# A change to a kernel

A Trainium2 kernel in raw Bass. Each change is traced through the code before it is run; then its result is given, and at the end why.

## The inputs

From the reference program:

~~~python
D_MODEL = 2048
BATCH = 1
SEQ = 256
DEPTH = 1
DEC_BATCH = 8
DEC_SEQ = 4
PAST_LEN = 1024
PAGE_SIZE = 128
HEAD_DIM = 64
MIX_A = D_MODEL // 2
H_A = MIX_A // HEAD_DIM
DIL_GROUPS = ((128, 1), (512, 4), (2048, 16))
WIN_MAX = 2048
N_BUCKETS = 32
MAX_DISTANCE = 2048
MIX_B = D_MODEL - MIX_A
H_B = 4
DV_B = MIX_B // H_B
DK_B = DV_B // 2
KEY_B = H_B * DK_B
GATE_RANK = 16
GATE_TAU = 16.0
GLA_CHUNK = 16
D_FF = ((8 * D_MODEL // 3 + 255) // 256) * 256
CONV_W = 3
EPS = 1e-6
ATTN_SCALE = HEAD_DIM ** -0.5
SPLIT_SIZES = (MIX_A, MIX_A, MIX_A, KEY_B, KEY_B, MIX_B, MIX_B, GATE_RANK)
IN_COLS = sum(SPLIT_SIZES)
kernel_name = 'hybrid_dilated_gla_convffn_step'
_drawn_inputs = setup_inputs
def setup_inputs(seed: int = 0) -> dict:
    key = jax.random.key(seed)
    ks = jax.random.split(key, 25)
    nrm = lambda i, shape, scale: scale * jax.random.normal(ks[i], shape, jnp.float32)
    gain = lambda i, shape: 1.0 + nrm(i, shape, 0.05)
    wbuf = min(WIN_MAX, PAST_LEN)
    return {
        'x_prompt': nrm(0, (BATCH, SEQ, D_MODEL), 1.0),
        'x_sample': nrm(1, (DEC_BATCH, DEC_SEQ, D_MODEL), 1.0),
        'cache_k_win': nrm(2, (DEPTH, DEC_BATCH, wbuf, H_A, HEAD_DIM), 1.0),
        'cache_v_win': nrm(3, (DEPTH, DEC_BATCH, wbuf, H_A, HEAD_DIM), 1.0),
        'state_gla': nrm(4, (DEPTH, DEC_BATCH, H_B, DK_B, DV_B), 1.0),
        'state_conv': nrm(5, (DEPTH, DEC_BATCH, CONV_W - 1, D_FF), 1.0),
        'c_prompt': nrm(6, (BATCH, D_MODEL), 1.0),
        'c_sample': nrm(7, (DEC_BATCH, D_MODEL), 1.0),
        'rel_bias': nrm(8, (N_BUCKETS, H_A), 0.5),
        'norm1_g': gain(9, (DEPTH, D_MODEL)),
        'norm2_g': gain(10, (DEPTH, D_MODEL)),
        'w_ada': nrm(11, (DEPTH, D_MODEL, 6 * D_MODEL), 0.5 * D_MODEL ** -0.5),
        'b_ada': nrm(12, (DEPTH, 6 * D_MODEL), 0.02),
        'w_in': nrm(13, (DEPTH, D_MODEL, IN_COLS), D_MODEL ** -0.5),
        'q_norm_g': gain(14, (DEPTH, HEAD_DIM)),
        'k_norm_g': gain(15, (DEPTH, HEAD_DIM)),
        'w_gate2': nrm(16, (DEPTH, GATE_RANK, KEY_B), GATE_RANK ** -0.5),
        'b_gate2': nrm(17, (DEPTH, KEY_B), 0.1),
        'a_out_g': gain(18, (DEPTH, HEAD_DIM)),
        'gla_out_g': gain(19, (DEPTH, DV_B)),
        'w_out': nrm(20, (DEPTH, D_MODEL, D_MODEL), D_MODEL ** -0.5),
        'w_up': nrm(21, (DEPTH, D_MODEL, 2 * D_FF), D_MODEL ** -0.5),
        'conv_w': nrm(22, (DEPTH, CONV_W, D_FF), CONV_W ** -0.5),
        'conv_b': nrm(23, (DEPTH, D_FF), 0.02),
        'w_down': nrm(24, (DEPTH, D_FF, D_MODEL), D_FF ** -0.5),
    }
def setup_inputs(seed=0):
    import zlib
    import numpy as np
    out = dict(_drawn_inputs(seed))
    spreads = {}
    factors = {'q_norm_g': 5.875, 'a_out_g': 5.344, 'gla_out_g': 8.0, 'conv_b': 27.297}
    for name, (base, spread) in spreads.items():
        noise = np.random.default_rng([zlib.crc32(name.encode()), seed]).standard_normal(out[name].shape)
        drawn = base * np.exp(spread * noise) if base else spread * noise
        out[name] = __import__('jax').numpy.asarray(drawn.astype(out[name].dtype))
    for name, factor in factors.items():
        out[name] = (out[name] * factor).astype(out[name].dtype)
    return out
~~~

## The kernel

This version passes the check below. Parts that the changes do not touch are left out, as marked.

~~~python
import math
from contextlib import ExitStack
import concourse.bass as bass
import numpy as np
from concourse import mybir
F32 = mybir.dt.float32
F32R = mybir.dt.float32r
ACT = mybir.ActivationFunctionType
ALU = mybir.AluOpType
AX_X = mybir.AxisListType.X
P = 128
D = 2048
SEQ = 256
NB, TS = 8, 4
NS = NB * TS
# ... lines 16 to 26 left out
NC9 = 1 + NB
# ... lines 28 to 52 left out
def constants():
# ... lines 54 to 68 left out
    add("own_batch", np.tile((a[:, None] // TS == np.arange(NB)[None]).astype(np.float32), (P // NS, 1)))
# ... lines 70 to 81 left out
    for g in range(NB // 2):
# ... lines 83 to 87 left out
class Steps:
    def __init__(self, sem, *names):
        self.sem, self.names, self.at = sem, names, 0
    def step(self, name):
        assert self.names[self.at] == name, (self.names[self.at], name)
        self.at = (self.at + 1) % len(self.names)
        return self.sem, 1
    def upto(self, name, turn=0):
        return self.sem, (turn + 1) * len(self.names) + self.names.index(name) + 1
def build(nc, a, o, bias_rows):
    ctx = ExitStack()
    with ctx:
        def sb(name, shape):
            return ctx.enter_context(nc.sbuf_tensor(name, shape, F32))
        def sem(name):
# ... lines 103 to 110 left out
        with ExitStack() as parts:
            parts.enter_context(nc.sbuf_tensor("before_kdm", [P, 40 * TOK], F32))
            kdm = sbr("kdm", [P, NB * P], parts)[:, :]
# ... lines 114 to 200 left out
        qe_own = qe_wide.rearrange("p (b c) -> p b c", b=NB)[:, :, 0:TS]
# ... lines 202 to 210 left out
        GW = 2 + SEQ + NB * 6
# ... lines 212 to 219 left out
        full = [sem(f"slot_full{s}") for s in range(SLOTS)]
        far_in = [sem(f"far_rows_in{s}") for s in range(SLOTS)]
        raw_used = sem("raw_slabs_used")
        gate_in = [sem(f"gate_slab_in{s}") for s in range(4)]
        lead_in = [sem(f"lead_slab_in{s}") for s in range(2)]
        first_in = [sem(f"first_slab_in{s}") for s in range(4)]
        fill_c = sem("condition_zeroed")
        first_row_out, second_row_out, third_row_out, last_shown, y_end_out = (
            sem(n) for n in ("last_first_rows", "last_second_rows", "last_third_rows", "last_prompt_tiles",
                             "last_y_rows_out"))
        last_vals_in = sem("last_values_in")
        vals_in = [sem(f"values_in{u}") for u in range(4)]
        hi_done = sem("chunks_hi")
        lo_done = sem("chunks_lo")
        used = sem("chunks_used")
        tile_a, tile_v = sem("first_tiles_kept"), sem("second_tiles_kept")
        act_hi, act_lo = sem("act_hi"), sem("act_lo")
        x_in = [sem(f"x_half_in{n}") for n in range(2)]
        con_in, c_in, vec_in, rel_in, temp_in, wglr_in, wg2_in, vrow_in = (
            sem(n) for n in ("con_in", "c_in", "vec_in", "rel_in", "temp_in", "wglr_in", "wg2_in",
                             "vrow_in"))
        btab_out = sem("bias_table_out")
        biasp_in = [sem(f"bias_pair_in{j}") for j in range(2)]
        pool_turns, row_turns, copy_turns = sem("pool_turns"), sem("row_turns"), sem("copy_turns")
        k_out, v_out = sem("k_rows_out"), sem("v_rows_out")
        stp_out = sem("prompt_state_out")
        conv_out = sem("conv_rows_out")
        y_out = sem("y_rows_out")
        kv_stored, conv_stored = (sem(f"{n}_stored") for n in ("kv_rows", "conv_rows"))
        s0_in, s0_out = sem("state_in"), sem("state_out")
        hist_in = [sem(f"history_in{j}") for j in range(2)]
        st = lambda name, *names: Steps(sem(name), *names)
        PT_ = st("prep_tensor", *(f"x{k}" for k in range(6)), "c", "x6", "x7", "vectors",
                 *(f"x{k}" for k in range(8, KD)), "bias_p", "bias_s")
        PV_ = st("prep_vector", *(f"x{k}" for k in range(6)), "c", "x6", "x7", "vectors",
                 *(f"x{k}" for k in range(8, KD)), "zero_rel", "rel_rows", "bias_p",
                 "bias_s0", "bias_s")
        PA_ = st("prep_scalar", "silu_c")
        NT = [st("norm1_tensor", "roots"), st("norm2_tensor", *(f"s{n}" for n in range(8)))]
        NA = [st("norm1_scalar", *(f"q{n}" for n in range(6)), "ln", "rs"),
              st("norm2_scalar", *(f"q{n}" for n in range(8)), "ln", "rs")]
        NM = [st("norm1_mean", "zero", "sum", "ms", "diag", "rs"), st("norm2_mean", "ms")]
        NX = st("norm2_scaled", *(f"x{n}" for n in range(8)))
        NP = st("norm1_rooted", *(f"t{j}" for j in range(4)))
        NH = [st("norm1_upper", "h0", "h1", "h2", "h3"), st("norm2_upper", "hs", "h0", "h1", "h2", "h3")]
        NG = [st("norm1_groups", "m", "s", "r0", "r1", "r2", "r3"), st("norm2_groups", "m", "s", "t0", "t1", "t2", "t3")]
        NS_ = [st("norm1_scale", "scale"), st("norm2_scale", "scale")]
        NL = [st("norm1_lower", "l0", "l1", "l2", "l3"), st("norm2_lower", "l0", "l1", "l2", "l3")]
        CV = st("prep_split_vector", "glr_lo")
        CA = st("prep_split_scalar", "glr_hi")
        AT = st("ada_tensor", "turn_a", "turn_b")
        AA = st("ada_scalar", "rows_a", "rows_b")
        AV = st("ada_vector", "mod")
        GT = st("glr_tensor", "done")
        GA = st("glr_scalar", "rows")
        TS_ = st("pair_sums", "sums")
        TT = st("pair_tensor", "kv_rows", "scores", "probT", "out")
        TO = st("pair_output", "out")
        TQ = st("pair_squares", "squares")
# ... lines 279 to 286 stand in the diff
        SK = [st(f"sample_key_copies{e}", *(f"k{n}" for n in range(e, 16, 2))) for e in range(2)]
        SA = st("sample_scalar", "exp", "probT", "orow")
        BT = st("late_ada_tensor", "turn0", "turn1")
        BS = st("late_ada_scalar", "rows0", "rows1")
        BV = st("late_ada_vector", "mod0", "mod1")
        RT = st("gla_tensor", "z", "vrows", "att_s", *(f"att{i}" for i in range(4)), "kdrows",
                *(f"att{i}" for i in range(4, 8)), "state", "os_rows", "o", "states0", "states1", "sum")
        RV = st("gla_vector", "z", "la", "cum", "rb", "dq", "dd", "zero_att", "qp", "qe", "ke", "kd",
                *(f"ki{i}" for i in range(4)), "kdr", "v_lo", *(f"ki{i}" for i in range(4, 8)), "att", "att_s", "kd_hi", "kd_lo", "kdm",
                "state0", "state1")
        RN = st("gla_output", "ms", "o0", "o1")
        RG = st("gla_gated", "o")
        RA = st("gla_scalar", "abs", "exp", "ln", "eq", "eqs", "eks", "ekd", "ekds", "dec", "vrows",
                *(f"ki{i}" for i in range(8)), "stp", "os_rows", "sq", "lnr", "rs")
        RS = st("gla_gates", "r0", "r1")
        OT = st("onorm_tensor", "sums0", "sums1")
        OA = st("onorm_scalar", "gla_hi", "sq0", "sq1", "ln0", "ln1", "rs0", "rs1", "hi0", "hi1")
        OV = st("onorm_vector", "gla_lo", "ms0", "ms1", "done0", "done1", "lo0", "lo1")
        UV = st("out_vector", *(x for n in range(4) for x in (f"s{n}", f"u{n}")))
        FT = st("up_tensor", "hist", "rows")
        FV = st("up_vector", "hist", "a0", "b0", "conv0", "act0", "a1", "b1", "conv1", "last", "act1")
        FA = st("up_scalar", "g0", "silu0", "g1", "silu1", "rows")
        FZ = st("first_fills", "keep", "zero_qd", "zero")
        DT = st("down_tensor", "t0", "t1", "t2")
        DV_ = st("down_vector", "s0", "u0", "s1", "u1")
        DA = st("down_scalar", "r0", "r1", "r2")
        SL_IN, SL_SAMP, SL_OUT, SL_UP, SL_DOWN = 32, 128, 144, 176, 264
        CH_IN, CH_OUT, CH_UP, CH_DOWN = 0, 96, 128, 304
        RAW_ADA2, RAW_OUT, RAW_END = 32, 80, 96
        LEAD = 2
        w_ada = a["w_ada"][0].rearrange("(k p) c -> p k c", p=P)
        w_in = a["w_in"][0].rearrange("(k p) c -> p k c", p=P)
        w_out = a["w_out"][0].rearrange("(k p) c -> p k c", p=P)
        w_up = a["w_up"][0].rearrange("(k p) c -> p k c", p=P)
        w_down = a["w_down"][0].rearrange("(k p) c -> p k c", p=P)
        valsf = vals[:, :, :].rearrange("p u c -> p (u c)")
        first_rows = [valsf[:, 2048 * u:2048 * u + 2048].rearrange("p (k c) -> p k c", k=4) for u in range(4)]
        def slab(s, k, c):
# ... lines 325 to 345 left out
            return 25 + n
        def head_at(h):
            return 28 + 8 * h
        def pair_at(p):
            return 63 + 4 * p
        def early_banks(j):
            return (2, 4) if j % 2 else (0, 1)
        def bank_of(n, t):
            return (2 * n + t) % 3
        LAST = pair_at(PAIRS - 1) + 6
        EVEN_LESS = 112
        LESS = (EVEN_LESS, 16, EVEN_LESS, 16)
        def in_slab(w):
            return 2 * (w % 2), 16 * (w // 2) + 32
        def in_chunk_of(store, j):
            if j < SPLIT:
                return store[:, :, 256 * (j % 2):256 * (j % 2) + 256]
            return store[:, 4 * (j % 2):4 * (j % 2) + 4, :]
        def out_chunk(m):
            return (m // 2 % 2, 2 - m // 4 * 2 + m % 2) if m < 8 else (m // 4, m % 4)
        def out_end(n):
            return (6, 8)[n] if n < 2 else 4 * n + 4
        def out_slab(w):
            t = SL_OUT + 2 * w
            return t % SLOTS, t // SLOTS * 16 + 16 - EVEN_LESS
        ADA_AT = [0, 1, 1, 2, 3, 3, 4, 5] + [6 + 7 * s // 8 for s in range(8)] + [13 + 7 * s // 8 for s in range(8)]
        LATE_AT = [22 + r // 2 * 3 for r in range(48)]
        def late_slab(r):
            return 1 + 2 * (r % 2), 16 * (r // 2) + 16 * 8
        def ada_home(s):
            if s < 8:
                return s // 4, (0, 2, 1, 3, 0, 1, 2, 3)[s], 16
            a = s - 8
            return (0, 1 + 2 * (a % 2), 32 + 16 * (a // 4)) if a % 4 < 2 else (2, a % 2, 16 + 16 * (a // 4))
        def gate_home(q):
            if 2 <= q < 6:
                return False, 1 + 2 * (q % 2), SL_OUT // SLOTS * 16 + (q // 2) * 16 - 16
            l = q + 1 if q < 2 else (q - 6) % 4
# ... lines 384 to 389 stand in the diff
        def head_pair(i, j):
            return 4 * (j // 2) + 2 * (i % 2) + j % 2
        HALF_KEYS = (CK + NS) // 2
        def states(b):
            return ps[:, 4 + 3 * (b % 4 // 2), DV * (b % 2):DV * (b % 2) + DV]
        block = ctx.enter_context(nc.Block())
        @block.sync
        def _(sp):
            def ada_load(s):
                i, at = s // 8, 512 * (s // 8) + D * (s // 4 % 2)
                place, slot, _ = ada_home(s)
                dst = slab(slot, 4, 512) if place == 0 else (first_rows, lead_rows)[place - 1][slot]
                sp.dma_start(dst, w_ada[:, 4 * (s % 4):4 * (s % 4) + 4, at:at + 512]
                             ).then_inc((full, first_in, lead_in)[place][slot], 16)
            def half_load(w, s, column, slot):
                sp.dma_start(slab(slot, 8, 256), w[:, 8 * (s % 2):8 * (s % 2) + 8, bass.ds(column, 256)]
                             ).then_inc(full[slot], 16)
            def half_loads(w, columns, chunks, which=range(8)):
                for s in which:
                    sp.wait_ge(lo_done, chunks + 2 * s - 6)
                    half_load(w, s, columns[s // 2], s % SLOTS)
            def in_load(w):
                if w < 2:
                    sp.wait_ge(raw_used, w + 1)
                else:
                    sp.wait_ge(lo_done, CH_IN + 2 * w - 2)
                slot = in_slab(w)[0]
                if w < SPLIT // 2:
                    c, e = w // 4, w % 4 * 2
                    sp.dma_start(slab(slot, 4, 512), w_in[:, 4 * c:4 * c + 4, P * UNITS[e]:P * UNITS[e] + 512]
                                 ).then_inc(full[slot], 16)
                else:
                    half_load(w_in, w % 2, P * UNITS[w // 2], slot)
            def out_half(w):
                n, c = out_chunk(2 * w)
                if w >= 2:
                    sp.wait_ge(lo_done, CH_OUT + 2 * w - 2)
                half_load(w_out, c // 2, 256 * n, out_slab(w)[0])
# ... lines 428 to 461 left out
            def cache_rows(g, u, half, values):
                cache = a["cache_v_win" if values else "cache_k_win"][0]
                batch = bass.ds(g * 2 + u // 2, 1)
                rows = cache[batch, :, :, :].rearrange("a s h d -> (a s) (h d)")[:, 512 * half:512 * half + 512]
# ... lines 466 to 471 left out
            def key_loads(g, us):
                for u in us:
                    sp.wait_ge(*ST.upto(f"k{8 * (1 - u % 2) + 5 + u // 2 * 2}", g - 1))
# ... lines 475 to 505 left out
            with sp.Fori(1, NB // 2 - 1) as g:
# ... lines 507 to 511 left out
            value_loads(NB // 2 - 1)
            sp.wait_ge(*ST.upto("k15", 3))
# ... lines 514 to 647 left out
        def _(pe):
            mm, turn = nc.tensor.matmul, nc.tensor.transpose
            for s_ in (PT_, *NT, AT, BT, GT, TS_, TT, ST, SO, RT, OT, FT, DT):
                pe.sem_inc(s_.sem, len(s_.names))
# ... lines 652 to 708 left out
            def early_slab(s):
                i, half = s // 8, s // 4 % 2
                if i and s % 4 == 0:
                    pe.wait_ge(*AA.upto("rows_b" if half else "rows_a", i - 1))
                place, slot, landed = ada_home(s)
                pe.wait_ge((full, first_in, lead_in)[place][slot], landed)
                ada_slab(7 if half else 3, s, slab(slot, 4, 512) if place == 0 else (first_rows, lead_rows)[place - 1][slot])
            def early_turn(i, half):
                pe.wait_ge(*AA.upto("rows_b" if half else "rows_a", i))
                if half == 0:
                    pe.wait_ge(*AV.upto("mod", i - 1))
                ada_turn(6 if half else 5).then_inc(*AT.step("turn_b" if half else "turn_a"))
# ... lines 721 to 780 left out
            def in_chunk(j):
# ... lines 782 to 795 left out
                elif c == 0:
# ... lines 797 to 822 left out
            def new_states(b0):
                for b in range(b0, b0 + 4):
# ... lines 825 to 830 left out
            def head(h, r):
# ... lines 832 to 857 left out
                if r == 5:
# ... lines 859 to 865 left out
                    for b in range(NB):
# ... lines 867 to 894 left out
            def pair(p, r):
# ... lines 896 to 901 left out
                if r == 2:
# ... lines 903 to 917 left out
                    last.then_inc(*TT.step("scores"))
# ... lines 919 to 926 left out
                    if p + 1 < PAIRS:
                        pe.wait_ge(*TV.upto("ms", p + 1))
                    for t in range(2):
                        for e in range(2):
                            h = slice(HD * e, HD * e + HD)
                            last = mm(ps[h, 4, P * t:SEQ], vrows[:, t, h], probT[:, e, SEQ * t:SEQ + P * t],
                                      start=(t == 0), stop=(t == 1))
                    last.then_inc(*TT.step("out"))
            pe.wait_ge(*PV_.upto("bias_s"))
            pe.wait_ge(*NM[0].upto("ms"))
            for j in range(LAST):
                if j < CH_OUT:
                    in_chunk(j)
                if j == 24:
                    gate_rank()
                if j - 1 in ADA_AT[3::4]:
                    half = ADA_AT[3::4].index(j - 1)
                    early_turn(1 + half // 2, half % 2)
                if j - 1 in LATE_AT[3::4]:
                    late_turn(LATE_AT.index(j - 1) // 4)
                for s in range(24):
                    if ADA_AT[s] == j:
                        early_slab(8 + s)
                for r in range(48):
                    if LATE_AT[r] == j:
                        late_ada(r)
                for h in range(H_B):
                    head(h, j - head_at(h))
                for p in range(PAIRS):
                    pair(p, j - pair_at(p))
            pe.wait_ge(*TO.upto("out", PAIRS - 1))
            def key_turns(g, n):
                i, j, u, m = key_tile(n)
                if j % 2 == 0 and i % 2 == 0:
                    pe.wait_ge(far_in[u], g * 16 + 16)
                    pe.wait_ge(full[u], g * 16 + (SL_SAMP // SLOTS * 16 + 16 - LESS[u]))
                pe.wait_ge(*SK[n % 2].upto(f"k{(n - 2) % 16}", g if n >= 2 else g - 1))
# ... lines 964 to 970 stand in the diff
                    pe.wait_ge(*SV.upto("biased", g - 1))
                if half == 0:
                    for e in range(2):
                        pe.wait_ge(*SK[e].upto(f"k{4 * j + 2 + e}", g))
                cols = slice(HALF_KEYS * half, HALF_KEYS * half + HALF_KEYS)
                for i in range(4):
# ... lines 977 to 990 stand in the diff
                for t in range(KT):
                    turn(ps[:, 6 + t // 4, P * (t % 4):P * (t % 4) + P], sc[:, P * t:P * t + P], ident)
                turn(ps[0:NS, 7, P:2 * P], sc[:, CK:CK + NS], ident).then_inc(*SO.step("probT"))
            def values(g):
                pe.wait_ge(*SA.upto("probT", g))
                pe.wait_ge(vrow_in, 16)
                for u in range(4):
                    pe.wait_ge(vals_in[u], g * 32 + 32)
                for t in range(KT):
                    if t == 3:
                        pe.wait_ge(last_vals_in, g * 64 + 64)
                    for i in range(4):
                        rows, b, at = slice(32 * i, 32 * i + 32), i // 2, 512 * t + 256 * (i % 2)
                        last = mm(ps[rows, 7, :], sT[:, t, rows], vals[:, 2 * b:2 * b + 2, at:at + 256],
                                  start=(t == 0), stop=False)
                    if t == 2:
                        last.then_inc(*SO.step("v0"))
                new = vrow_s.rearrange("p (h c) -> p h c", h=2)
                for i in range(4):
                    rows, at = slice(32 * i, 32 * i + 32), 256 * (i % 2)
                    last = mm(ps[rows, 7, :], sT[0:NS, KT, rows], new[:, :, at:at + 256], start=False, stop=True)
                last.then_inc(*SO.step("v"))
            def output(g):
                pe.wait_ge(*SA.upto("orow", g))
# ... lines 1015 to 1034 stand in the diff
            probabilities(NB // 2 - 1)
            idle_products(0, 2)
            values(NB // 2 - 1)
            idle_products(0, 1)
            output(NB // 2 - 1)
            idle_products(0, 6)
            pe.wait_ge(*SV.upto("out", 3))
            def head_sums(n):
                pe.wait_ge(*OA.upto(f"sq{n}"))
                if n:
                    pe.wait_ge(*OV.upto("ms0"))
                for k in range(4):
                    last = mm(ps[:, 4 + k, 0:TOK], halves, proj[:, 8 + 4 * n + k, :], start=True, stop=True)
                last.then_inc(*OT.step(f"sums{n}"))
            def out_product(m):
                n, c = out_chunk(m)
                j = CH_OUT + m
                pe.wait_ge(lo_done, j + 1)
                if m == 0:
                    pe.wait_ge(*OV.upto("gla_lo"))
                if m in (4, 5):
                    pe.wait_ge(*OV.upto(f"lo{m - 4}"))
                if n >= 2 and c == 0:
                    pe.wait_ge(*UV.upto(f"u{(n - 2) % 4}", (n - 2) // 4))
                first, last_c = (2, 1) if n < 2 else (0, 3)
                for k in range(4):
                    for t in range(2):
                        w = slice(256 * k + P * t, 256 * k + P * t + P)
                        last = three(ps[:, 2 * (n % 2) + t, 0:TOK], whi[:, j % BUFS, w], wlo[:, j % BUFS, w],
                                     hhi[:, 4 * c + k, :], hlo[:, 4 * c + k, :], c == first and k == 0,
                                     c == last_c and k == 3)
                last.then_inc(used, 1)
            head_sums(0)
            for m in range(32):
                if m == 2:
                    pe.wait_ge(*BS.upto(*late("rows", 12)))
                out_product(m)
                if m == 0:
# ... lines 1073 to 1171 left out
        def _(act):
# ... lines 1173 to 1175 left out
            for s_ in (PA_, *NA, *NH, CA, AA, BS, GA, TA, SA, SK[0], RA, RS, OA, FA, DA):
                act.sem_inc(s_.sem, len(s_.names))
# ... lines 1178 to 1239 left out
            def ada_rows(i, half):
                act.wait_ge(raw_used, 8 * i + 4 * half + 4)
                act.wait_ge(*AT.upto("turn_a" if half else "turn_b", i - 1 + half))
                f(mrow[:, :], ps[:, 7 if half else 3, :], ACT.Copy).then_inc(*AA.step("rows_b" if half else "rows_a"))
# ... lines 1244 to 1340 left out
                            part = prob[:, e, P * q:P * q + P * (q + 1)]
                            c = 2 * e + q
                            last = f(part, part, ACT.Exp, bias=stat[:, c:c + 1], accum_out=stat[:, 4 + c:5 + c])
                    last.then_inc(*TA.step("exp"))
                if r == 5:
                    act.wait_ge(*TT.upto("probT", p))
                    act.wait_ge(*TT.upto("out", p - 1))
                    f(probT, ps[:, 6:8, 0:384], ACT.Copy).then_inc(*TA.step("probT"))
            for j in range(1, LAST):
                if j <= 8:
                    early_copy(j - 1)
                if j > SPLIT and j % 4 == 0 and j <= CH_OUT:
                    tile_copy(j // 4 - 1)
                if j + 3 < CH_OUT:
                    in_hi(j + 3)
                for a_ in range(4, 24):
                    if ADA_AT[a_ - 4] == j - 1:
                        lead_load(a_)
                for r in range(48):
                    if (LATE_AT[r - 2] if r >= 2 else ADA_AT[20 + r]) == j - 1:
                        late_load(r)
                if j == 20:
                    act.wait_ge(wglr_in, 16)
                    f(ghi[:, :, :], wglr, ACT.Copy).then_inc(*CA.step("glr_hi"))
                if j == 25:
                    act.wait_ge(*GT.upto("done"))
                    f(glrT, ps[0:RANK, 5, 0:TOK], ACT.Copy).then_inc(*GA.step("rows"))
                if j - 1 in ADA_AT[3::4]:
                    half = ADA_AT[3::4].index(j - 1)
                    ada_rows(1 + half // 2, half % 2)
                if j - 2 in ADA_AT[7::8]:
                    norm_hi(1 + ADA_AT[7::8].index(j - 2))
                if j - 1 in LATE_AT[3::4]:
                    late_rows(LATE_AT.index(j - 1) // 4)
                for h in range(H_B):
                    head(h, j - head_at(h))
                for p in range(PAIRS):
                    pair(p, j - pair_at(p))
# ... lines 1379 to 1385 stand in the diff
            def softmax(g):
                act.wait_ge(*SV.upto("max", g))
                f(sc, sc, ACT.Exp, bias=stat[:, 0:1], accum_out=stat[:, 1:2]).then_inc(*SA.step("exp"))
            def probabilities(g):
                act.wait_ge(*SO.upto("probT", g))
                act.wait_ge(*SO.upto("v", g - 1))
                f(sT[:, 0:4, :].rearrange("p t c -> p (t c)"), ps[:, 6, :], ACT.Copy)
                f(sT[:, 4, :], ps[:, 7, 0:P], ACT.Copy)
                f(sT[0:NS, 5, :], ps[0:NS, 7, P:2 * P], ACT.Copy).then_inc(*SA.step("probT"))
            def output(g):
# ... lines 1396 to 1416 stand in the diff
            f(hhi[:, 8:16, :], proj[:, 40:48, :], ACT.Copy).then_inc(*OA.step("gla_hi"))
            hi_of(out_slab, CH_OUT, 0)
            act.wait_ge(*SV.upto("out", 3))
            for n in range(2):
                f(proj[:, 8 + 4 * n:12 + 4 * n, :], proj[:, 4 * n:4 * n + 4, :], ACT.Square).then_inc(*OA.step(f"sq{n}"))
            for j in range(1, 4):
                hi_of(out_slab, CH_OUT, j)
            for n in range(2):
                m = proj[:, 8 + 4 * n:12 + 4 * n, :]
                act.wait_ge(*OV.upto(f"ms{n}"))
                f(m, m, ACT.Ln).then_inc(*OA.step(f"ln{n}"))
            late_rows(12)
            for n in range(2):
                m = proj[:, 8 + 4 * n:12 + 4 * n, :]
                act.wait_ge(*OA.upto(f"ln{n}"))
                f(m, m, ACT.Exp, scale=-0.5).then_inc(*OA.step(f"rs{n}"))
            hi_of(out_slab, CH_OUT, 4)
            for n in range(2):
                act.wait_ge(*OV.upto(f"done{n}"))
                f(hhi[:, 4 * n:4 * n + 4, :], proj[:, 4 * n:4 * n + 4, :], ACT.Copy).then_inc(*OA.step(f"hi{n}"))
            for j in range(5, 32 + LEAD):
                if j < 32:
                    hi_of(out_slab, CH_OUT, j)
                else:
                    hi(0, j - 32, SL_UP, CH_UP)
                if j in (9, 11, *range(15, 32, 4)):
                    norm2_square((j - 9) // 2 if j < 15 else (j - 7) // 4)
            norm2_square(7)
            f(ln_first, ones[:, 0:1], ACT.Ln)
            act.wait_ge(stp_out, 64)
            root(1, rs)
            late_rows(13)
            for j in range(2):
                norm2_hi(j)
            for j in range(2, 4):
                hi(0, j, SL_UP, CH_UP)
                norm2_hi(j)
# ... lines 1454 to 1536 left out
        def _(dve):
            v = nc.vector
            for s_ in (PV_, *NM, *NG, *NS_, NP, *NL, CV, AV, BV, TQ, TV, TO, SQ, SV, SK[1], RV, RN, RG, OV, UV, NX, FV, FZ, DV_):
                dve.sem_inc(s_.sem, len(s_.names))
# ... lines 1541 to 1621 left out
            def by_batch(t, n):
                return modT[:, t:t + n, 1:NC9].rearrange("p k (b a) -> p k b a", a=1).to_broadcast([P, n, NB, TS])
# ... lines 1624 to 1726 left out
            def head(h, r):
# ... lines 1728 to 1740 left out
                if r == 2:
# ... lines 1742 to 1756 left out
                    v.tensor_tensor(kd[:, SEQ:TOK].rearrange("p (b t) -> p b t", t=TS),
                                    cs[:, :, TS - 1:TS].to_broadcast([P, NB, TS]), cs,
# ... lines 1759 to 1787 left out
                if r == 6:
# ... lines 1789 to 1797 left out
                    v.tensor_tensor(kdm.rearrange("p (b c) -> p b c", b=NB),
                                    kd_parts.bitcast(F32).rearrange("p (a c) -> p a c", a=1).to_broadcast([P, NB, P]),
                                    own_batch.rearrange("p (b a) -> p b a", a=1).to_broadcast([P, NB, P]),
                                    ALU.mult).then_inc(*RV.step("kdm"))
                if r in (7, 8):
                    b0 = 4 * (r - 7)
                    dve.wait_ge(*RT.upto(f"states{r - 7}", h))
                    for b in range(b0, b0 + 4):
# ... lines 1806 to 1822 left out
            def pair(p, r):
# ... lines 1824 to 1843 left out
                if r == 3:
# ... lines 1845 to 1849 left out
                    dve.wait_ge(*TT.upto("scores", p))
# ... lines 1851 to 1867 left out
                    dve.wait_ge(*TV.upto("recip", p))
                    for e in range(2):
                        for q in range(2):
                            c = 2 * e + q
                            part = prob[:, e, P * q:P * q + P * (q + 1)]
                            last = v.tensor_scalar(part, part, stat[:, 8 + c:9 + c], None, ALU.mult)
                    last.then_inc(*TV.step("norm"))
                if r == 6:
                    dve.wait_ge(*TT.upto("out", p))
                    v.tensor_copy(proj[:, p, 0:SEQ], ps[:, 4, 0:SEQ]).then_inc(*TO.step("out"))
            for j in range(1, LAST + 1):
                if j <= SPLIT:
                    early_copy(j - 1)
                elif j % 4 == 0 and j <= CH_OUT:
                    tile_copy(j // 4 - 1)
                if j + 3 < CH_OUT:
                    in_lo(j + 3)
                if j == 21:
                    dve.wait_ge(*CA.upto("glr_hi"))
                    v.tensor_tensor(glo[:, :, :], wglr, ghi[:, :, :].bitcast(F32), ALU.subtract).then_inc(*CV.step("glr_lo"))
                if j == 27:
                    keep_ones()
                if j - 2 in ADA_AT[7::8]:
                    i = 1 + ADA_AT[7::8].index(j - 2)
                    dve.wait_ge(*AT.upto("turn_b", i))
                    mod(i)
                    norm_group(i)
                    norm_lo(i)
                if j - 2 in LATE_AT[3::4]:
                    late_mod(LATE_AT.index(j - 2) // 4)
                for h in range(H_B):
                    head(h, j - head_at(h))
                for p in range(PAIRS):
                    pair(p, j - pair_at(p))
                if j % 4 == 1 and j // 4 > R0:
                    gate(j // 4 - 1)
            dve.wait_ge(*PV_.upto("bias_s"))
            dve.wait_ge(*TT.upto("kv_rows", PAIRS - 1))
# ... lines 1906 to 1912 stand in the diff
                        src = qS[h, :, bass.ds(g * 8 + TS * (i // 2), TS)].rearrange("p (j u r) t -> p u j r t", j=2, u=2)
                        last = v.tensor_copy(qd_blocks(qd, h, 128 * i + TS * e), src[:, i % 2])
                last.then_inc(*SQ.step("qd"))
# ... lines 1916 to 1927 stand in the diff
                for out, src, bias in ((sc[:, 0:hk], ps[:, 4, 0:hk], bias_s[:, 0:hk]),
                                       (sc[:, hk:CK], ps[:, 5, 0:CK - hk], bias_s[:, hk:CK]),
# ... lines 1930 to 1935 stand in the diff
            def norm_scores(g):
                dve.wait_ge(*SA.upto("exp", g))
                v.reciprocal(stat[:, 2:3], stat[:, 1:2]).then_inc(*SV.step("recip"))
                dve.wait_ge(*SV.upto("recip", g))
                v.tensor_scalar(sc, sc, stat[:, 2:3], None, ALU.mult).then_inc(*SV.step("norm"))
            def output(g):
                dve.wait_ge(*SO.upto("oT", g))
                for e in range(2):
                    h = slice(HD * e, HD * e + HD)
                    for i in range(4):
                        dst = proj[h, 0:8, bass.ds(g * 8 + (SEQ + TS * (i // 2)), TS)].rearrange(
                            "p (j u r) t -> p u j r t", j=2, u=2)
# ... lines 1948 to 1967 stand in the diff
                v.tensor_scalar(proj[:, 8 + 4 * n:12 + 4 * n, :], ps[:, 4:8, 0:TOK], 1 / HD, EPS, ALU.mult,
                                ALU.add).then_inc(*OV.step(f"ms{n}"))
            dve.wait_ge(*OA.upto("gla_hi"))
            v.tensor_tensor(hlo[:, 8:16, :], proj[:, 40:48, :], hhi[:, 8:16, :].bitcast(F32),
                            ALU.subtract).then_inc(*OV.step("gla_lo"))
            lo_of(out_slab, CH_OUT, 0)
            head_means(0)
            lo_of(out_slab, CH_OUT, 1)
            head_means(1)
            for j in range(2, 4):
                lo_of(out_slab, CH_OUT, j)
            norm_scale(1, 0, KD)
            for n in range(2):
                k = slice(4 * n, 4 * n + 4)
                dve.wait_ge(*OA.upto(f"rs{n}"))
                v.scalar_tensor_tensor(out=proj[:, k, :], in0=proj[:, k, :], scalar=small[:, AO:AO + 1],
                                       in1=proj[:, 8 + 4 * n:12 + 4 * n, :], op0=ALU.mult,
                                       op1=ALU.mult).then_inc(*OV.step(f"done{n}"))
            lo_of(out_slab, CH_OUT, 4)
            for n in range(2):
                k = slice(4 * n, 4 * n + 4)
                dve.wait_ge(*OA.upto(f"hi{n}"))
                v.tensor_tensor(hlo[:, k, :], proj[:, k, :], hhi[:, k, :].bitcast(F32),
                                ALU.subtract).then_inc(*OV.step(f"lo{n}"))
            def gated(gate, tile, psum, out, steps, n, i, end=False):
                tmp = tmp_s[:, 64 * (n % 2):64 * (n % 2) + 64]
                ts = tmp.rearrange("p (n b t) -> p n b t", n=2, b=NB)
                gs = modT[:, bass.ds(tile + gate, 2), 1:NC9].rearrange("p n (b a) -> p n b a", a=1)
                v.tensor_tensor(ts, psum[:, :, SEQ:TOK].rearrange("p n (b t) -> p n b t", t=TS),
                                gs.to_broadcast([P, 2, NB, TS]), ALU.mult).then_inc(*steps.step(f"s{n}"))
                for m in range(2):
                    last = v.scalar_tensor_tensor(
                        out=out(m)[:, 0:SEQ], in0=psum[:, m, 0:SEQ],
                        scalar=modT[:, bass.ds(tile + (gate + m), 1), 0:1].rearrange("p a b -> p (a b)"),
                        in1=xT[:, bass.ds(tile + m, 1), 0:SEQ].rearrange("p a c -> p (a c)"),
                        op0=ALU.mult, op1=ALU.add)
                if end:
# ... lines 2005 to 2051 left out
            def up_turn(i, split, end=False):
# ... lines 2053 to 2082 left out
                v.tensor_copy(gpad[:, :, 2 + SEQ:GW].rearrange("p n (b t) -> p n b t", t=6)[:, :, :, 0:2],
                              ps[:, 4, 0:64].rearrange("p (n b r) -> p n b r", n=4, b=NB)).then_inc(*FV.step("hist"))
# ... lines 2085 to 2143 left out
def samples_of(cv, lo):
    v = cv[:, :, lo:lo + TS]
    part, blk = list(v.ap[0]), list(v.ap[1])
    return bass.AP(v.tensor, v.offset, [part, blk, [6, NB], [1, TS]])
_OUTS = [("y_p", (SEQ, D)), ("y_s", (NS, D)), ("new_k_p", (SEQ, 1024)), ("new_v_p", (SEQ, 1024)),
         ("new_gla_p", (H_B, DK, DV)), ("new_conv_p", (2, D_FF)), ("new_k_s", (NS, 1024)), ("new_v_s", (NS, 1024)),
         ("new_gla_s", (NB, H_B, DK, DV)), ("new_conv_s", (2 * NB, D_FF))]
def kernel(**inputs):
# ... lines 2152 to 2166 left out
    return (g["y_p"].reshape(1, SEQ, D), g["y_s"].reshape(NB, TS, D),
            g["new_k_p"].reshape(1, 1, SEQ, H_A, HD), g["new_v_p"].reshape(1, 1, SEQ, H_A, HD),
            g["new_gla_p"].reshape(1, 1, H_B, DK, DV), g["new_conv_p"].reshape(1, 1, 2, D_FF),
            g["new_k_s"].reshape(1, NB, TS, H_A, HD), g["new_v_s"].reshape(1, NB, TS, H_A, HD),
            g["new_gla_s"].reshape(1, NB, H_B, DK, DV), g["new_conv_s"].reshape(1, NB, 2, D_FF))
~~~

## The check

Each version is built for the chip and then run in the instruction-level simulator with its race detector on. The run must end, and the outputs must be finite and agree with the reference within bounds. A version can fail by a data race, a semaphore race, a deadlock, NaN or inf, wrong values, a read of memory that it has not written, or a refusal by the build. The simulator fills memory that was never written with NaN and refuses most reads of bytes that still belong to an earlier tile.

## Change 1, to the kernel above

~~~diff
--- before.py
+++ after.py
@@ -279,8 +279,8 @@
         TV = st("pair_vector", "ms", "q", "k", "samples", "krows", "vrows", "biased",
                 "max", "recip", "norm")
         TA = st("pair_scalar", "ln", "rs", "exp", "probT")
-        ST = st("sample_tensor", *(f"k{n}" for n in range(8)), "b0", *(f"k{n}" for n in range(8, 12)), "b1",
-                *(f"k{n}" for n in range(12, 16)), "b2", "b3")
+        ST = st("sample_tensor", *(f"k{n}" for n in range(4)), "b3", *(f"k{n}" for n in range(4, 8)), "b0",
+                *(f"k{n}" for n in range(8, 12)), "b1", *(f"k{n}" for n in range(12, 16)), "b2")
         SO = st("sample_output_tensor", "probT", "v0", "v", "oT")
         SQ = st("sample_queries", "qd")
         SV = st("sample_vector", "biased", "max", "recip", "norm", "out")
@@ -384,6 +384,8 @@
             return True, l, 16 if q < 2 else 16 * ((q - 6) // 4 + (2 if l in (1, 2) else 1))
         def late(name, G):
             return f"{name}{G % 2}", G // 2
+        def scored(j, g):
+            return ST.upto(f"b{j}", g + 1 if j == 3 else g)
         def key_tile(n):
             j, i = n // 4, n % 4
             return i, j, 2 * (i // 2) + 1 - j // 2, 2 * (i % 2) + j % 2
@@ -964,7 +966,12 @@
                 for t in range(KT):
                     last = turn(ps[:, 2 * (n % 2) + t // 4, P * (t % 4):P * (t % 4) + P],
                                 slab(u, KT, 512)[:, t, P * m:P * m + P], ident)
-                last.then_inc(*ST.step(f"k{n}"))
+                if g == 0 and n == 3:
+                    ST.step("k3")
+                    ST.step("b3")
+                    last.then_inc(ST.sem, 2)
+                else:
+                    last.then_inc(*ST.step(f"k{n}"))
             def scores(g, j, half):
                 if j + half == 0:
                     pe.wait_ge(*SQ.upto("qd", g))
@@ -977,14 +984,13 @@
                     q = qd[:, 32 * (4 * i + j):32 * (4 * i + j) + 32]
                     last = mm(ps[32 * i:32 * i + 32, 4 + half, 0:HALF_KEYS], q, kcT[:, (4 * j + i) % 8, cols],
                               start=(j == 0), stop=(j == 3))
-                if half:
+                if half and g == NB // 2 - 1 and j == 3:
+                    last.then_inc(ST.sem, 5)
+                elif half:
                     last.then_inc(*ST.step(f"b{j}"))
-            def key_batch(g, j):
-                for half in range(2):
-                    for n in range(2):
-                        key_turns(g, 4 * j + 2 * half + n)
-                    if j:
-                        scores(g, j - 1, half)
+            def two_turns(g, j, half):
+                for n in range(2):
+                    key_turns(g, 4 * j + 2 * half + n)
             def probabilities(g):
                 pe.wait_ge(*SV.upto("norm", g))
                 pe.wait_ge(*SV.upto("out", g - 1))
@@ -1015,20 +1021,29 @@
                 for j in range(4):
                     last = turn(ps[:, 6, P * j:P * j + P], orow[:, P * j:P * j + P], ident)
                 last.then_inc(*SO.step("oT"))
-            key_batch(0, 0)
+            for half in range(2):
+                two_turns(0, 0, half)
             for g in range(NB // 2):
-                key_batch(g, 1)
+                for half in range(2):
+                    two_turns(g, 1, half)
+                    scores(g, 0, half)
                 if g:
                     probabilities(g - 1)
+                two_turns(g, 2, 0)
+                scores(g, 1, 0)
+                if g:
                     values(g - 1)
-                key_batch(g, 2)
+                two_turns(g, 2, 1)
+                scores(g, 1, 1)
                 if g:
                     output(g - 1)
-                key_batch(g, 3)
                 for half in range(2):
+                    two_turns(g, 3, half)
+                    scores(g, 2, half)
+                for half in range(2):
+                    if g < NB // 2 - 1:
+                        two_turns(g + 1, 0, half)
                     scores(g, 3, half)
-                if g < NB // 2 - 1:
-                    key_batch(g + 1, 0)
             gate_slab(0)
             gate_slab(1)
             idle_products(0, 4)
@@ -1379,7 +1394,7 @@
             def key_copy(g, n):
                 i, j = key_tile(n)[0:2]
                 act.wait_ge(*ST.upto(f"k{n}", g))
-                act.wait_ge(*ST.upto(f"b{(j - 2) % 4}", g if j >= 2 else g - 1))
+                act.wait_ge(*scored((j - 2) % 4, g if j >= 2 else g - 1))
                 f(kcT[:, n % 8, 0:512], ps[:, 0, :], ACT.Copy)
                 f(kcT[:, n % 8, CK:CK + NS], kS[:, head_pair(i, j), :], ACT.Copy)
                 f(kcT[:, n % 8, 512:CK], ps[:, 1, 0:P], ACT.Copy).then_inc(SK[0].sem, 1)
@@ -1396,21 +1411,21 @@
                 act.wait_ge(*SO.upto("v", g))
                 act.wait_ge(*SO.upto("oT", g - 1))
                 f(orow, ps[:, 7, :], ACT.Copy).then_inc(*SA.step("orow"))
-            key_copy(0, 0)
-            key_copy(0, 2)
+            for n in range(0, 6, 2):
+                key_copy(0, n)
             for g in range(NB // 2):
-                key_copy(g, 4)
                 key_copy(g, 6)
                 if g:
                     probabilities(g - 1)
+                key_copy(g, 8)
+                if g:
                     output(g - 1)
-                for n in range(8, 16, 2):
+                for n in range(10, 16, 2):
                     key_copy(g, n)
                 if g < NB // 2 - 1:
-                    key_copy(g + 1, 0)
+                    for n in range(0, 6, 2):
+                        key_copy(g + 1, n)
                 softmax(g)
-                if g < NB // 2 - 1:
-                    key_copy(g + 1, 2)
             probabilities(NB // 2 - 1)
             output(NB // 2 - 1)
             act.wait_ge(*RG.upto("o", 3))
@@ -1906,7 +1921,8 @@
             v.memset(qd, 0.0).then_inc(*FZ.step("zero_qd"))
             dve.wait_ge(*FZ.upto("zero_qd"))
             def queries(g):
-                dve.wait_ge(*ST.upto("b3", g - 1))
+                if g:
+                    dve.wait_ge(*scored(3, g - 1))
                 for e in range(2):
                     h = slice(HD * e, HD * e + HD)
                     for i in range(4):
@@ -1916,12 +1932,12 @@
             def key_copy(g, n):
                 i, j = key_tile(n)[0:2]
                 dve.wait_ge(*ST.upto(f"k{n}", g))
-                dve.wait_ge(*ST.upto(f"b{(j - 2) % 4}", g if j >= 2 else g - 1))
+                dve.wait_ge(*scored((j - 2) % 4, g if j >= 2 else g - 1))
                 v.tensor_copy(kcT[:, n % 8, 0:512], ps[:, 2, :])
                 v.tensor_copy(kcT[:, n % 8, CK:CK + NS], kS[:, head_pair(i, j), :])
                 v.tensor_copy(kcT[:, n % 8, 512:CK], ps[:, 3, 0:P]).then_inc(SK[1].sem, 1)
             def maxima(g):
-                dve.wait_ge(*ST.upto("b3", g))
+                dve.wait_ge(*scored(3, g))
                 dve.wait_ge(*SO.upto("probT", g - 1))
                 sd = HD ** -0.5
                 hk = HALF_KEYS
@@ -1930,6 +1946,8 @@
                                        (sc[:, CK:CK + NS], ps[:, 5, CK - hk:hk], bias_s[:, bass.ds(g * NS + CK, NS)])):
                     last = v.scalar_tensor_tensor(out=out, in0=src, scalar=sd, in1=bias, op0=ALU.mult, op1=ALU.add)
                 last.then_inc(*SV.step("biased"))
+                if g < NB // 2 - 1:
+                    queries(g + 1)
                 dve.wait_ge(*SV.upto("biased", g))
                 v.tensor_reduce(out=stat[:, 0:1], in_=sc, axis=AX_X, op=ALU.max,
                                 negate=True).then_inc(*SV.step("max"))
@@ -1948,20 +1966,22 @@
                         last = v.tensor_copy(dst[:, i % 2], own_heads(ps, h, 32 * i + TS * e))
                 last.then_inc(*SV.step("out"))
             queries(0)
-            key_copy(0, 1)
-            key_copy(0, 3)
+            for n in range(1, 8, 2):
+                key_copy(0, n)
             for g in range(NB // 2):
-                for n in range(5, 16, 2):
+                for n in range(9, 16, 2):
                     if g and n == 13:
                         output(g - 1)
                     key_copy(g, n)
+                if g < NB // 2 - 1:
+                    key_copy(g + 1, 1)
+                    key_copy(g + 1, 3)
                 maxima(g)
                 if g < NB // 2 - 1:
-                    queries(g + 1)
-                    key_copy(g + 1, 1)
+                    key_copy(g + 1, 5)
                 norm_scores(g)
                 if g < NB // 2 - 1:
-                    key_copy(g + 1, 3)
+                    key_copy(g + 1, 7)
             output(NB // 2 - 1)
             def head_means(n):
                 dve.wait_ge(*OT.upto(f"sums{n}"))
~~~

### Trace

**Step 1. Hunks.**
- Tuple of `ST`: still 20 names; `b3` now follows `k3`.
- `scored(j, g)`: maps b3 of group g to turn g+1.
- `key_turns`: the k3 of group 0 adds 2 to `ST.sem`.
- `scores`: the last b3 adds 5; `two_turns` replaces `key_batch`.
- Tensor loop: keys 0..3 of group g+1 go between scores(g,2) and scores(g,3); `values` moves between the two halves of scores 1. Banks 0–3, 4–5, 6–7.
- Scalar: waits use `scored`; copies 0, 2, 4 of the next group precede `softmax`. Writes `kcT`.
- Vector: `queries(0)` loses its wait; `queries(g+1)` moves inside `maxima`; copies are reordered.

**Step 2. Do the step names still come in the builder's order?** `step` asserts the name at `self.at`. Start: k0, k1, k2, then `ST.step("k3")`, `ST.step("b3")`, so `at` is 5 (k4). Iteration 0 gives k4..k7, b0 (scores(0,0,1)), k8..k11, b1, k12..k15, b2, and `at` wraps to 0. Then k0, k1 of group 1, scores(0,3,0) without increment, k2, k3, scores(0,3,1) stepping b3. For group 1 `g == 0` is false, so k3 steps normally. Iteration 3 ends at b2 with `at` 0, and its b3 bypasses `step`. No assertion trips.

**Step 3. The values.** `pe.sem_inc` seeds 20. `upto(name, turn)` is 20(turn+1)+index+1. Group 0: k3 carries 23 to 25, and `scored(3, -1)` is `upto("b3", 0)` = 25. b2 of group 0 reaches 40; b3 of group 0 is turn 1, 45. After b2 of group 3 the count is 100; the add of 5 makes 105, and `scored(3, 3)` is upto("b3", 4) = 105. No printed wait asks for 101 to 104. `scored(2, -1)` is upto("b2", -1) = 20, the seed. The PSUM page states that matmuls start and complete in program order, and all these increments sit on PE instructions, so each value has one meaning.

**Step 4. Are adds of 2 and 5 allowed?** The Trainium skill's overview says compute semaphores increment by 1, given as a constraint beside the DMA 16. The printed code increments compute semaphores by more only through `sem_inc(s_.sem, len(s_.names))`, a different instruction. `then_inc` takes a value; no printed text shows it refusing 2 or 5 on a matmul. This remains a residual risk.

**Step 5. `kcT` reuse.** Slot is n % 8. Copies of j=0 overwrite slots 0–3, last read by scores(g-1,2); the wait is b2 of g-1. Copies of j=1 overwrite slots 4–7, last read by scores(g-1,3); `scored(3, g-1)` is upto("b3", g), incremented on the second half. Copies of j=2, 3 wait on b0, b1 of the same g, turn unchanged. For copy (1,4): 45, which is exactly after scores(0,3,1). Using plain b3 with g-1 would have been one group early; `scored` fixes that. The reads are covered.

**Step 6. `SK` counts.** Scalar copies run 0,2,4 | 6,8,10,12,14,0,2,4 | 6 and so on; Vector runs 1,3,5,7 | 9,11,13,15,1,3,5,7. Both follow the name order, so each raw `then_inc(SK[..].sem, 1)` lands on its proper count. In iteration 3 the next-group copies are guarded, and each engine ends at 14 or 15.

**Step 7. Key PSUM banks 0–3.** Turn n waits on copy n-2. k0 of group 1 waits on copy 14 of group 0, k1 on 15, k2 and k3 on copies 0 and 1 of group 1. Even n use banks 0–1, read by Scalar; odd n banks 2–3, read by Vector. The order is by semaphore in every trip.

**Step 8. Score banks 4–5.** Can key turns or `values` in between disturb an open accumulation? The zero region is one bank by written quadrants; turns write 0–3, `values` writes bank 7, `probabilities` 6–7. scores(g+1,0,0) waits `SV.upto("biased", g)` (shown as g-1 in its own index), so Vector has read banks 4–5 before start=True. Nothing else touches them.

**Step 9. Deadlock, iteration 0 into 1.** PE: k15, b2, k0', k1', scores(0,3,0) waiting on copies 14, 15, then k2', k3' waiting on copies 0', 1', then b3. Vector reaches copy 15, then 1' (needs k1', b2), 3' (needs k3'), then `maxima(0)` (needs b3). Scalar does 14, 0', 2', 4'; 4' needs k4' and b3, and k4' needs only copy 2'. Then `softmax(0)` needs max, which Vector gives. PE k5' needs 3'; scores(1,0,0) needs biased(0) and qd(1), both inside `maxima(0)`; k6' needs 4', k7' needs 5', which Vector does right after `maxima`. Scalar 6' needs k6'. Vector norm then 7'. No cycle here.

**Step 10. Middle trip, g=1 continued.** PE `probabilities(0)` needs norm(0), done before 7'. k8 needs copy 6, k9 copy 7. scores(1,1,0) follows. `values(0)` needs `SA` probT(0): Scalar does it after copy 6. Scalar copy 8 needs k8 and b0, both earlier on PE. k10 needs copy 8, k11 copy 9. Scalar `output(0)` needs v(0), issued before k10. PE `output(0)` needs orow(0); Vector `output(0)` before copy 13 needs oT(0), which precedes k12 on PE. Every wait points backward in PE order.

**Step 11. Last trip.** Iteration 3 issues scores(3,3,0), scores(3,3,1) with no next turns; `maxima(3)` waits 105 and gets it. `queries(4)` is guarded. The tail runs norm, probabilities, values, output unchanged.

**Step 12. `qd`.** `queries(0)` drops a wait for 20, the seed only, so it ordered no read; `zero_qd` is still waited. `queries(g+1)` waits `scored(3, g)`, after the last product that reads group g's queries. `SQ` steps in order.

**Step 13. `sc`, `stat`, `sT`.** `maxima(1)` waits probT(0), so the transposes of `sc` are done. The max still waits biased after the inserted `queries`, whose copies touch only `qd`. `probabilities` of Scalar waits v of g-1 before overwriting `sT`. `SV`, `SA` and `SO` steps remain biased, max, recip, norm, out; exp, probT, orow; probT, v0, v, oT.

**Step 14. Slab loads.** Slot u=1 serves n 0,1,4,5, u=3 serves 2,3,6,7, u=0 ends at 13, u=2 at 15; `key_loads` waits exactly those k names, renumbered by `upto`. The bodies around lines 475–511 are left out. A load order there putting slots 0 and 2 of g behind v of g-1 would stall k8; the visible `Fori(1, 3)` followed by `value_loads(3)` suggests keys of g+1 are loaded in body g, where v of g-1 comes before. An unseen wait naming b3 would also shift; none is printed.

**Step 15. Weighing.** No fault found. The riskiest new access is copy 4..7 of g+1 overwriting `kcT` near scores(g,3), closed by `ST.upto(f"b{j}", g + 1 if j == 3 else g)`. Residual doubt lies in the adds of 2 and 5 and the unseen load order. The forecast is a pass.

Verdict before the run: it passes the check (chance of passing: 86 in 100).

### Result

The version passed the check. It also gave the right result on a Trainium2 chip.

## Why change 1 passed

A near version deadlocked:

~~~text
DeadlockException: Deadlock detected!
simulate(): machine quiescent with 43 timeline(s) still parked — deadlock:
  core 0 I-14301: parked on SemWait { wait: SyncWait { sync_type: semaphore, id: 196, ant_name: Some("sample_tensor"), wait_mode: sem_ge_imm, wait_value: Some(26), wait_reg: None }, receive_overhead_ns: 4 }
  core 0 I-16988: parked on SemWait { wait: SyncWait { sync_type: semaphore, id: 196, ant_name: Some("sample_tensor"), wait_mode: sem_ge_imm, wait_value: Some(25), wait_reg: None }, receive_overhead_ns: 7 }
[cut]
~~~

From that version to this one:

~~~diff
--- before.py
+++ after.py
@@ -1922,5 +1922,6 @@
             dve.wait_ge(*FZ.upto("zero_qd"))
             def queries(g):
-                dve.wait_ge(*scored(3, g - 1))
+                if g:
+                    dve.wait_ge(*scored(3, g - 1))
                 for e in range(2):
                     h = slice(HD * e, HD * e + HD)
~~~

The place most easily broken is the start. `ST` now has 20 names with `b3` fifth, so `scored(3, -1)`, that is `upto("b3", 0)`, is 25. The seed is 20; k0, k1, k2 raise it to 23, and k3 of group 0 adds 2 through `last.then_inc(ST.sem, 2)`, giving 25.

k3 first waits for Vector's copy 1 (`SK[n % 2].upto(f"k{(n - 2) % 16}", ...)`). Vector runs `queries(0)` before `key_copy(0, 1)`. In the near version `queries(0)` waited for 25, so Vector waited on k3 and k3 on Vector. The parked wait for 25 is likely that one. The parked wait for 26 is k4, likely Scalar's `key_copy(0, 4)`. The message names no engine.

`if g:` keeps `queries(0)` from waiting, and nothing has yet read `qd` then; `zero_qd` is still waited for. Copies 4 to 7 of group 0 also wait for 25, but `key_copy(0, 0)` and `key_copy(0, 1)`, the copies that k2 and k3 need, stand before them on their engines, so k3 can issue. Later, `scored` moves b3 one turn on: 45 for group 0, and 105 at the end through the add of 5.

The rule, from the code and the message: a wait must not stand ahead, on its own queue, of work that its increment needs.

The trace in hindsight. One detail is false: step 1 puts keys 0..3 of group g+1 between scores(g,2) and scores(g,3), but keys 2 and 3 stand between the two halves of scores(g,3), as steps 2 and 9 rightly have it. Step 3 decided most: its values 23 to 25, 45, 100 and 105 recount correctly, and 105 is the only wait above 100. Step 12 rightly finds that the dropped wait was for the seed of 20. Step 9 begins at k15 of group 0, so the opening trip, where the near version stuck on 25, was never run by hand; the trace did not say why `queries(0)` must skip `scored(3, -1)`. Step 14 rested on left-out load lines and a guess about their order. The result settles its doubt, and that of step 4: adds of 2 and 5 on a matmul or transpose were accepted by build, simulator and chip.

To carry over. When a step is moved within a cyclic list of semaphore names, recompute its value for the turn before the first, and check that the first waiter does not stand ahead of work which the increment for that value needs.
